# A change to a kernel

A Trainium2 kernel in raw Bass. Each change is traced through the code before it is run; then its result is given, and at the end why.

## The inputs

From the reference program:

~~~python
D_MODEL = 1024
BATCH = 1
SEQ = 256
DEPTH = 2
N_A = DEPTH // 2
N_B = DEPTH - N_A
D_FF = 2816
LRU_WIDTH = D_MODEL
LRU_BLOCKS = 4
LRU_BW = LRU_WIDTH // LRU_BLOCKS
CONV_W = 4
LRU_C = 8.0
N_HEADS = 16
HEAD_DIM = 64
D_ATTN = N_HEADS * HEAD_DIM
Q_BLOCK = 128
EPS = 1e-6
GRID_W = 64
CTX_LEN = 256
FOUR_GROUPS = 4
FOUR_GC = D_MODEL // 8
FOUR_WIDTH = FOUR_GROUPS * FOUR_GC
NA_HEADS = 8
NA_HEAD_DIM = D_MODEL // 16
NA_WIDTH = NA_HEADS * NA_HEAD_DIM
NA_WIN_ROWS = 8
NA_WIN_COLS = 16
POOL_SIZES = (2, 4, 8, 16)
POOL_GC = D_MODEL // len(POOL_SIZES)
MLP_HIDDEN = 4 * D_MODEL
N_MOD = 6
RMS_EPS = 1e-6
N_EVEN = (DEPTH + 1) // 2
N_ODD = DEPTH // 2
_drawn_inputs = setup_inputs
def setup_inputs(seed=0):
    out = dict(first_inputs(seed))
    for name, value in second_inputs(seed + 1).items():
        if name != "x":
            out[name + "_2"] = value
    return out
def setup_inputs(seed=0):
    import zlib
    import numpy as np
    out = dict(_drawn_inputs(seed))
    spreads = {}
    factors = {'ffn1_norm': 8.0,
     'mix_norm': 4.568,
     'a_b_r': 8.0,
     'a_b_i': 8.0,
     'kv_norm': 5.112,
     'k_norm': 8.0,
     'q_norm': 8.0,
     'ffn2_norm': 8.0,
     'norm1_g_2': 7.466,
     'norm2_g_2': 14.7,
     'q_norm_g_2': 24.853,
     'k_norm_g_2': 8.0,
     'rpb_2': 64.0,
     'pool_scale_2': 28.168}
    for name, (base, spread) in spreads.items():
        noise = np.random.default_rng([zlib.crc32(name.encode()), seed]).standard_normal(out[name].shape)
        drawn = base * np.exp(spread * noise) if base else spread * noise
        out[name] = __import__('jax').numpy.asarray(drawn.astype(out[name].dtype))
    for name, factor in factors.items():
        out[name] = (out[name] * factor).astype(out[name].dtype)
    return out
~~~

## The kernel

This version passes the check below. Parts that the changes do not touch are left out, as marked.

~~~python
from contextlib import ExitStack
import numpy as np
from concourse import bass, mybir
F32 = mybir.dt.float32
F32R = mybir.dt.float32r
ALU = mybir.AluOpType
ACT = mybir.ActivationFunctionType
AX_X = mybir.AxisListType.X
P = 128
D = 1024
T = 256
NC = D // P
FF = 2816
FFS = FF // P
MLP = 4096
MLS = MLP // P // 2
CONV = 4
HD = 64
EPS = 1e-6
# ... lines 20 to 23 left out
AHEAD = 6
FFU = 4 * FFS + 2
MODG = 6
# ... lines 27 to 30 left out
AT = {}
_n = 0
for _name, _count in PHASES:
    AT[_name] = _n
    _n += _count
UNITS = _n
# ... lines 37 to 39 left out
COL = {n: NC * i for i, n in enumerate(SMALL)}
# ... lines 41 to 44 left out
NSMALL = COL["kg"] + 4
CC = {"ident": 0, "ones": 128, "tri": 256, "headsum": 384, "stick": 512, "colmask": 896, "headbc": 960}
NCONST = CC["headbc"] + NC * P
NLATE = 1024 + 2 * P
# ... lines 49 to 62 stand in the diff
STEPS = {"ffn0": 0, "ffn1": FFS, "ffn2": 2 * FFS, "ffn3": 3 * FFS, "mlp0": 4 * FFS, "mlp1": 4 * FFS + MLS}
class Signals:
    def __init__(self, sem):
# ... lines 66 to 76 left out
        self.operand_hi = sem("operand_hi")
        self.operand_ready = sem("operand_ready")
# ... lines 79 to 81 left out
        self.pool_sum = sem("pool_sum")
        self.ssq_ready = sem("ssq_ready")
        self.ms_psum = sem("ms_psum")
        self.ms_ready = sem("ms_ready")
        self.root_ready = sem("root_ready")
# ... lines 87 to 92 stand in the diff
        self.cond_silu = sem("cond_silu")
        self.cond_hi_ready = sem("cond_hi_ready")
        self.cond_ready = sem("cond_ready")
# ... lines 96 to 147 left out
        self.dft3 = sem("dft3")
        self.pool_norm = sem("pool_norm")
        self.pool_u = sem("pool_u")
        self.pool_turned = sem("pool_turned")
        self.pool_tok = sem("pool_tok")
        self.pooled = sem("pooled")
        self.tab_ready = sem("tab_ready")
        self.na_z = sem("na_z")
        self.na_s = sem("na_s")
        self.na_max = sem("na_max")
        self.na_e = sem("na_e")
        self.na_p = sem("na_p")
# ... lines 160 to 162 left out
def build(nc, stream, x_in, ctx_in, small, consts, late, poolmat, tab, out):
    with ExitStack() as es:
# ... lines 165 to 169 left out
        x_t = sb("x", NC * T)
        u_hi_t = sb("u_hi", NC * 2 * T, F32R)
        u_lo_t = sb("u_lo", NC * 2 * T, F32R)
# ... lines 173 to 175 left out
        rstd = sb("rstd", T)
# ... lines 177 to 181 left out
        buf = [sb(f"buf{n}", 2048) for n in range(5)]
        buf5 = sb("buf5", NC * (T + CONV - 1))
        psum = es.enter_context(nc.psum_tensor("psum", [P, 8, 512], F32))
        x = x_t[:, :].rearrange("p (k t) -> p k t", k=NC)
        u_hi = u_hi_t[:, :].rearrange("p (k t) -> p k t", k=NC)
        u_lo = u_lo_t[:, :].rearrange("p (k t) -> p k t", k=NC)
        u_hif = u_hi_t[:, :].bitcast(F32).rearrange("p (k t) -> p k t", k=NC)
# ... lines 189 to 195 left out
        t2, sil, h32 = buf5[:, 0:512], buf5[:, 512:768], buf5[:, 768:1280]
        mod_rows = buf5[0:4, 1280:1792]
        ms, root_t = nrm[:, 0:512], nrm[:, 512:1024]
# ... lines 199 to 204 left out
        ident, ones, tri = (cst[:, CC[n]:CC[n] + P] for n in ("ident", "ones", "tri"))
# ... lines 206 to 213 left out
        def ty(name, k=0, n=1):
            return tiny[:, TY[name] + k:TY[name] + k + n]
        def part(l, n, k=None, c=0):
            if k is None:
                return mod[:, l, NC * n:NC * (n + 1), c]
            return mod[:, l, NC * n + k, c:c + 1]
        def half(b):
            return slice(b * 512, (b + 1) * 512)
        def bank2(b):
            return psum[:, b, :].rearrange("p (k t) -> p k t", k=2)
        def over2(row):
            return row.unsqueeze(1).broadcast_to([P, 2, T])
        def sem(name):
            return es.enter_context(nc.semaphore(name))
        S = Signals(sem)
# ... lines 229 to 232 left out
        def _(sp):
# ... lines 234 to 237 left out
            for pair in range(RING // 2):
                load(pair, stream[pair])
                if pair == 0:
                    sp.dma_start(x_t[:, :], x_in).then_inc(S.x_in, 16)
                if pair == 1:
                    sp.dma_start(cst[:, 0:CC["tri"]], consts[:, 0:CC["tri"]]).then_inc(S.consts_in, 16)
            with sp.Fori(1, UNITS // RING) as i:
                for slot in range(RING // 2):
                    sp.wait_ge(S.lo_ready, RING * i + 2 * slot + 2 - RING)
                    load(slot, stream[i * (RING // 2) + slot])
            sp.wait_ge(S.out_done, 4 * 16)
        @block.gpsimd
# ... lines 250 to 262 stand in the diff
            for n, name in enumerate(NORMS):
                if name == "ctx":
                    pool.dma_start(buf[3][:, :], ctx_in).then_inc(S.ctx_in, 16)
                if name == "woe":
                    pool.wait_ge(S.acc_ready, 4 * ACC["ffn3"] + 4)
# ... lines 268 to 278 left out
        def _(act):
            sc = nc.scalar
            nxt = [0]
            def split_hi(c, i=0):
                slot = c % RING
                act.wait_ge(raw_landed[slot // 2], 16 * (c // RING + 1 + i))
                if c >= RING or not isinstance(i, int):
                    act.wait_ge(S.unit_used, RING * i + c - RING + 2)
                u = slice(slot * UNIT, (slot + 1) * UNIT)
                sc.activation(w_hi[:, u], raw[:, u], ACT.Copy).then_inc(S.hi_ready, 1)
            def pump_to(last):
                while nxt[0] <= min(last, UNITS - 1):
                    split_hi(nxt[0])
                    nxt[0] += 1
            def x_updated(name, b):
                if name == "start":
                    act.wait_ge(S.x_in, 16)
                    act.wait_ge(S.params_in, 16)
                else:
                    act.wait_ge(S.acc_read, 4 * RD[name] + b + 1)
            def square(n, src, b):
                if b == 0 and n:
                    act.wait_ge(S.ms_psum, n)
                sc.activation(buf[4][:, half(b)], src[:, half(b)], ACT.Square).then_inc(S.sq_ready, 1)
            def root(n):
                act.wait_ge(S.ms_ready, n + 1)
                sc.activation(root_t[:, 0:T], ms[:, 0:T], ACT.Sqrt).then_inc(S.root_ready, 1)
            def gain_operand(gain, name, norm=True, early=0):
                for b in range(4):
                    x_updated(name, b)
                    for k in (2 * b, 2 * b + 1):
                        sc.activation(u_hi[:, k, 0:T], x[:, k, :], ACT.Identity, scale=col(gain, k))\
                          .then_inc(S.operand_hi, 1)
# ... lines 312 to 316 left out
            def norm_only(name):
                for b in range(4):
                    x_updated(name, b)
                    square(NRM[name], x_t, b)
                root(NRM[name])
            def normed_operand(n, shift):
                for k in range(NC):
                    act.wait_ge(S.full_ready, NC * n + k + 1)
                    sc.activation(u_hi[:, k, 0:T], ck(buf[3])[:, k, :], ACT.Identity, bias=shift(k))\
                      .then_inc(S.operand_hi, 1)
            def swiglu(name):
                c0, h0, g0 = AT[name], STEPS[name], MODG * int(name[3])
                def copy_rows(g):
# ... lines 330 to 332 left out
                    sc.activation(mod_rows, psum[0:4, 6, :], ACT.Copy).then_inc(S.mod_copied, 1)
                def hidden(j, par, c, i=0, n_units=4, rows=None):
                    act.wait_ge(S.up_scaled, h0 + j + 1)
                    sc.activation(sil, t2[:, 0:T], ACT.Silu).then_inc(S.gated, 1)
                    for n in range(min(n_units, 2)):
                        split_hi(c + n, i)
                    act.wait_ge(S.hid_f32, h0 + j + 1)
                    sc.activation(hid_hi[:, par, 0:T], h32[:, 0:T], ACT.Copy).then_inc(S.hid_hi_ready, 1)
                    if rows is not None:
                        copy_rows(rows)
                    for n in range(2, n_units):
                        split_hi(c + n, i)
                pump_to(c0 + 7)
                with act.Fori(0, (FFS - 2) // 4) as i:
                    for s in range(4):
                        hidden(4 * i + s, s % 2, c0 + 8 + 4 * s, 2 * i, rows=g0 + i if s == 1 else None)
                hidden(FFS - 2, 0, c0 + FFU - 2)
                nxt[0] = c0 + FFU + 2
# ... lines 351 to 377 stand in the diff
                    sc.activation(buf[4][:, half(b)], t[:, half(b)], ACT.Square).then_inc(S.head_sq, 1)
            def head_root(name, w):
                act.wait_ge(S.head_ms, HN[name] + 1)
                sc.activation(root_t[0:16, 0:w], ms[0:16, 0:w], ACT.Sqrt).then_inc(S.head_root, 1)
            act.wait_ge(S.params_in, 16)
            sc.activation(ty("cond", n=16), col("cond", n=16), ACT.Silu).then_inc(S.cond_silu, 1)
            act.wait_ge(S.cond_silu, 1)
            sc.activation(cond[:, :, 0:2], ty("cond", n=16).rearrange("p (k c) -> p k c", c=2), ACT.Copy).then_inc(S.cond_hi_ready, 1)
            act.wait_ge(S.lam_abs, 1)
            sc.activation(ty("e", n=NC), ty("negabs", n=NC), ACT.Exp).then_inc(S.lam_exp, 1)
            pump_to(1)
            for b in range(4):
                x_updated("start", b)
                for k in (2 * b, 2 * b + 1):
                    sc.activation(u_hi[:, k, 0:T], x[:, k, :], ACT.Identity, scale=col("ffn1_0", k))\
                      .then_inc(S.operand_hi, 1)
# ... lines 394 to 422 left out
            act.wait_ge(S.ms_psum, NRM["ffn0"] + 1)
            act.wait_ge(S.gates_read, NC)
            for k in range(NC):
                sc.activation(tn[:, k, :], r[:, k, :], ACT.Tanh, scale=ty("sp8", k)).then_inc(S.lru_tanh, 1)
# ... lines 427 to 429 left out
            for k in range(NC):
                sc.activation(r[:, k, :], r[:, k, :], ACT.Exp, scale=ty("nsp8", k)).then_inc(S.lru_decay, 1)
# ... lines 432 to 437 left out
            def y_hi(b):
                act.wait_ge(S.lru_y, b + 1)
                sc.activation(u_hi[:, 2 * b:2 * b + 2, 0:T], ck(buf[1])[:, 2 * b:2 * b + 2, :], ACT.Copy)\
                  .then_inc(S.operand_hi, 2)
# ... lines 442 to 460 left out
            act.wait_ge(S.ms_psum, NRM["ffn1"] + 1)
# ... lines 462 to 471 left out
            act.wait_ge(S.ms_ready, NRM["ctx"] + 1)
            sc.activation(root_t[:, T:2 * T], ms[:, T:2 * T], ACT.Sqrt).then_inc(S.root_ready, 1)
# ... lines 474 to 481 left out
            act.wait_ge(S.ms_psum, NRM["ffn2"] + 1)
# ... lines 483 to 485 left out
            def decay_terms(g):
# ... lines 487 to 492 left out
                sc.activation(d, d, ACT.Exp, scale=-1.0).then_inc(S.e_ready, 1)
                act.wait_ge(S.e_ready, g + 1)
                sc.activation(d, d, ACT.Ln, bias=1.0).then_inc(S.l_ready, 1)
            sc.preload_act_table_set("natural_log_exp_and_others")
            decay_terms(0)
            for g in range(NC + 1):
# ... lines 499 to 504 left out
                if g:
                    act.wait_ge(S.o_ready, g)
                    sc.activation(u_hi[:, g - 1, 0:T], psum[:, 4 + 2 * ((g - 1) % 2), 0:T], ACT.Copy)\
                      .then_inc(S.operand_hi, 1)
# ... lines 509 to 515 left out
            act.wait_ge(S.ms_psum, NRM["ffn3"] + 1)
# ... lines 517 to 523 left out
            for g in range(4):
# ... lines 525 to 534 left out
                sc.activation(hid_hi[:, g % 2, 0:T], psum[:, 6, 0:T], ACT.Copy).then_inc(S.mixed_hi, 1)
                act.wait_ge(S.dft3, g + 1)
                sc.activation(u_hi[:, g, 0:T], psum[:, 7, 0:T], ACT.Copy).then_inc(S.operand_hi, 1)
# ... lines 538 to 543 left out
            def na_turn(n):
# ... lines 545 to 548 left out
                dst = pt[h % 2].rearrange("p (k q) -> p k q", k=4)[:, :, qt * P:(qt + 1) * P]
                sc.activation(dst, psum[:, 2 + qt, :].rearrange("p (k q) -> p k q", k=4), ACT.Copy)\
                  .then_inc(S.na_tout, 1)
            def na_hi(m):
                act.wait_ge(S.na_o, 2 * m + 2)
                sc.activation(u_hi[:, 4 + m, 0:T], psum[:, 4 + m % 2, 0:T], ACT.Copy).then_inc(S.operand_hi, 1)
            na_exp(0)
            for n in range(16):
                if n < 15:
                    na_exp(n + 1)
                na_turn(n)
                if n < 5:
                    pump_to(AT["woe"] + n)
                if n % 4 == 0 and n:
# ... lines 563 to 572 stand in the diff
                    for k in (2 * step, 2 * step + 1):
                        act.wait_ge(S.pool_norm, k + 1)
                        sc.activation(v[:, k, :], v[:, k, :], ACT.Identity, bias=part(1, 0, k)).then_inc(S.pool_u, 1)
                if 1 <= step < 5:
                    g = step - 1
                    act.wait_ge(S.pool_turned, g + 1)
                    sc.activation(buf[1][:, half(g)], psum[:, 4 + g, :], ACT.Copy).then_inc(S.pool_tok, 1)
                if 2 <= step < 6:
                    g = step - 2
# ... lines 582 to 592 stand in the diff
                act.dma_start(out[:, half(b)], x_t[:, half(b)]).then_inc(S.out_done, 16)
        @block.vector
        def _(dve):
            ve = nc.vector
            nxt = [0]
# ... lines 598 to 602 left out
            def split_lo(c, i=0):
                dve.wait_ge(S.hi_ready, RING * i + c + 1)
                u = slice((c % RING) * UNIT, (c % RING + 1) * UNIT)
                ve.tensor_tensor(w_lo[:, u], raw[:, u], w_hi[:, u].bitcast(F32), ALU.subtract).then_inc(S.lo_ready, 1)
            def pump_to(last):
                while nxt[0] <= min(last, UNITS - 1):
                    split_lo(nxt[0])
                    nxt[0] += 1
            def acc_ready(name, b):
                dve.wait_ge(S.acc_ready, 4 * ACC[name] + b + 1)
            def inverse_root(m, r, y):
                link(ve.reciprocal(y, r))
                link(ve.scalar_tensor_tensor(r, y, -0.5, m, ALU.mult, ALU.mult))
                link(ve.tensor_tensor(r, r, y, ALU.mult))
                return ve.scalar_tensor_tensor(y, r, 1.5, y, ALU.add, ALU.mult)
# ... lines 618 to 624 stand in the diff
            def update_x(name, coef=None, banks=range(4)):
                for b in banks:
                    acc_ready(name, b)
                    if coef is None or isinstance(coef, float):
                        ins = ve.scalar_tensor_tensor(x_t[:, half(b)], psum[:, b, :], coef or 1.0, x_t[:, half(b)],
                                                      ALU.mult, ALU.add)
                    else:
                        for k in (2 * b, 2 * b + 1):
                            ins = ve.scalar_tensor_tensor(x[:, k, :], bank2(b)[:, k % 2, :], coef(k), x[:, k, :],
                                                          ALU.mult, ALU.add)
                    ins.then_inc(S.acc_read, 1)
            def gain_operand_lo(op, gain, first=0, end=NC):
                for k in range(first, end):
                    dve.wait_ge(S.operand_hi, NC * OPS[op] + k + 1)
                    ve.scalar_tensor_tensor(u_lo[:, k, 0:T], x[:, k, :], col(gain, k), u_hif[:, k, 0:T],
                                            ALU.mult, ALU.subtract).then_inc(S.operand_ready, 1)
            def update_and_operand(name, op, gain, coef):
                for b in range(5):
                    if b < 4:
                        acc_ready(name, b)
                        ve.scalar_tensor_tensor(x_t[:, half(b)], psum[:, b, :], coef, x_t[:, half(b)],
                                                ALU.mult, ALU.add).then_inc(S.acc_read, 1)
                    if b:
                        for k in (2 * b - 2, 2 * b - 1):
# ... lines 649 to 654 stand in the diff
                    if b < 4:
                        for k in (2 * b, 2 * b + 1):
                            ve.scalar_tensor_tensor(v[:, k, :], x[:, k, :], gain(k), rstd[:, :], ALU.mult, ALU.mult)\
                              .then_inc(S.full_ready, 1)
                    if b:
                        for k in (2 * b - 2, 2 * b - 1):
                            dve.wait_ge(S.operand_hi, NC * OPS[op] + k + 1)
                            ve.scalar_tensor_tensor(u_lo[:, k, 0:T], v[:, k, :], shift(k), u_hif[:, k, 0:T],
                                                    ALU.add, ALU.subtract).then_inc(S.operand_ready, 1)
            def swiglu(name):
                c0, h0, g0 = AT[name], STEPS[name], MODG * int(name[3])
                l, j0 = int(name[3]) // 2, 4 * MODG * (int(name[3]) % 2)
                def hidden(j, par, c, i=0, n_units=4):
                    dve.wait_ge(S.up_ready, h0 + j + 1)
                    ve.tensor_tensor(t2.rearrange("p (k t) -> p k t", k=2), bank2(4 + par), over2(rstd[:, :]),
                                     ALU.mult).then_inc(S.up_scaled, 1)
                    if n_units:
                        split_lo(c, i)
                    dve.wait_ge(S.gated, h0 + j + 1)
                    ve.tensor_tensor(h32[:, 0:T], sil, t2[:, T:2 * T], ALU.mult).then_inc(S.hid_f32, 1)
                    if n_units > 1:
                        split_lo(c + 1, i)
                    dve.wait_ge(S.hid_hi_ready, h0 + j + 1)
                    ve.tensor_tensor(hid_lo[:, par, 0:T], h32[:, 0:T], hid_hif[:, par, 0:T], ALU.subtract)\
                      .then_inc(S.hid_ready, 1)
                    for n in range(2, n_units):
                        split_lo(c + n, i)
# ... lines 682 to 694 left out
            def modulation(l, j, g):
                dve.wait_ge(S.mod_turned, g + 1)
                where = bass.ds(j, 4) if not isinstance(j, int) else slice(j, j + 4)
                ve.tensor_reduce(mod[:, l, where, :], psum[:, 7, 0:16].rearrange("p (m t c) -> p m c t", m=4, t=2),
                                 AX_X, ALU.add).then_inc(S.mod_read, 1)
            def modulation_bias(l):
                dve.wait_ge(S.mod_read, 2 * MODG * (l + 1))
                bias = prm[:, COL["bmod"] + 48 * l:COL["bmod"] + 48 * (l + 1)].unsqueeze(2).broadcast_to([P, 48, 2])
                link(ve.tensor_tensor(mod[:, l, :, :], mod[:, l, :, :], bias, ALU.add))
            def scale_gain(dst, l, n, gain, c=0):
# ... lines 705 to 733 stand in the diff
                dve.wait_ge(S.head_sum, n + 1)
                ve.tensor_scalar(ms[0:16, 0:w], psum[0:16, HEAD_BANK[name], 0:w], 1.0 / HD, EPS, ALU.mult, ALU.add)\
                  .then_inc(S.head_ms, 1)
                dve.wait_ge(S.head_root, n + 1)
                inverse_root(ms[0:16, 0:w], root_t[0:16, 0:w], head_rs[0:16, 0:w]).then_inc(S.head_rs, 1)
                for b in range(chunks * w // 512):
                    dve.wait_ge(S.head_bc, HNP[name] + b + 1)
                    ve.scalar_tensor_tensor(t[:, half(b)], t[:, half(b)], col(gain), psum[:, b0 + b, :],
# ... lines 742 to 749 left out
            ve.tensor_scalar(ty("negabs", n=NC), ty("negabs", n=NC), -1.0, None, ALU.mult).then_inc(S.lam_abs, 1)
# ... lines 751 to 773 left out
            ve.tensor_scalar(ty("sp8", n=NC), poly, 8.0, None, ALU.mult).then_inc(S.lam_ready, 1)
            ve.tensor_scalar(ty("nsp8", n=NC), poly, -8.0, None, ALU.mult).then_inc(S.lam_ready, 1)
# ... lines 776 to 781 left out
            def xc_lo(b):
                dve.wait_ge(S.xc_hi, b + 1)
                ve.tensor_tensor(u_lo[:, 2 * b:2 * b + 2, T:2 * T], xc[:, 2 * b:2 * b + 2, :],
                                 u_hif[:, 2 * b:2 * b + 2, T:2 * T], ALU.subtract).then_inc(S.xc_lo, 1)
            for b in range(4):
                base = 2 * (CONV - 1) * b
                for tap in range(1, CONV):
                    for kk in range(2):
# ... lines 790 to 794 left out
                        ve.scalar_tensor_tensor(xc[:, k, :], pad[:, k, tap:tap + T], col(f"cw{tap}", k), xc[:, k, :],
                                                ALU.mult, ALU.add).then_inc(S.conv_tap, 1)
# ... lines 797 to 805 left out
            def mult_square(b):
# ... lines 807 to 809 left out
                ve.scalar_tensor_tensor(buf[4][:, half(b)], buf[0][:, half(b)], 1.0, buf[4][:, half(b)],
                                        ALU.add, ALU.mult).then_inc(S.lru_m2, 1)
# ... lines 812 to 826 left out
            def y_lo(b):
                dve.wait_ge(S.operand_hi, NC * OPS["y"] + 2 * b + 2)
                ve.tensor_tensor(u_lo[:, 2 * b:2 * b + 2, 0:T], ck(buf[1])[:, 2 * b:2 * b + 2, :],
                                 u_hif[:, 2 * b:2 * b + 2, 0:T], ALU.subtract).then_inc(S.operand_ready, 2)
# ... lines 831 to 878 left out
            dve.wait_ge(S.ms_psum, NRM["ctx"] + 1)
            ve.tensor_scalar(ms[:, T:2 * T], psum[:, 7, 0:T], 1.0 / D, EPS, ALU.mult, ALU.add).then_inc(S.ms_ready, 1)
# ... lines 881 to 885 left out
            dve.wait_ge(S.root_ready, NRM["ctx"] + 1)
# ... lines 887 to 892 left out
                    ins = ve.tensor_scalar(ck(buf[3])[:, k, :], ck(buf[3])[:, k, :], ty("Gc", k), part(0, 0, k, 1),
                                           ALU.mult, ALU.add)
                ins.then_inc(S.ctx_full, 1)
            for b in range(4):
                dve.wait_ge(S.ctx_hi, b + 1)
                ve.tensor_tensor(u_lo[:, 2 * b:2 * b + 2, T:2 * T], ck(buf[3])[:, 2 * b:2 * b + 2, :],
                                 u_hif[:, 2 * b:2 * b + 2, T:2 * T], ALU.subtract).then_inc(S.ctx_lo, 1)
# ... lines 900 to 918 left out
            def softplus(g):
                dve.wait_ge(S.l_ready, g + 1)
                d = sp_slots[g % 2]
                ve.scalar_tensor_tensor(d, z_slots[g % 4], 0.0, d, ALU.max, ALU.add).then_inc(S.sp_ready, 1)
# ... lines 923 to 925 left out
            for g in range(NC + 1):
                if g:
                    dve.wait_ge(S.cum_ready, g)
                    z, b = by_head(z_slots[(g - 1) % 4]), 4 + 2 * ((g - 1) % 2)
                    ve.tensor_tensor(z, z, psum[:, b:b + 2, 0:STICK], ALU.subtract).then_inc(S.w_arg, 1)
# ... lines 931 to 934 left out
                if g:
                    dve.wait_ge(S.operand_hi, NC * OPS["att"] + g)
                    ve.tensor_tensor(u_lo[:, g - 1, 0:T], psum[:, b, 0:T], u_hif[:, g - 1, 0:T], ALU.subtract)\
                      .then_inc(S.operand_ready, 1)
# ... lines 939 to 950 left out
            link(ve.tensor_tensor(ty("Gp", n=NC), part(1, 2), col("pscale", n=NC), ALU.mult))
# ... lines 952 to 975 left out
            for g in range(4):
# ... lines 977 to 979 left out
                dve.wait_ge(S.operand_hi, NC * OPS["mixed"] + g + 1)
                ve.tensor_tensor(u_lo[:, g, 0:T], psum[:, 7, 0:T], u_hif[:, g, 0:T], ALU.subtract)\
                  .then_inc(S.operand_ready, 1)
# ... lines 983 to 989 left out
            def na_scores(n):
# ... lines 991 to 1004 left out
                link(ve.tensor_reduce(ty("na", a), s, AX_X, ALU.max))
                ve.tensor_scalar(ty("na", a + 1), ty("na", a), -1.0, None, ALU.mult).then_inc(S.na_max, 1)
            def na_normalise(n):
# ... lines 1008 to 1010 left out
                ve.tensor_scalar(s, s, ty("na", a + 3), None, ALU.mult).then_inc(S.na_p, 1)
            def na_lo(m):
                dve.wait_ge(S.operand_hi, NC * OPS["mixed"] + 4 + m + 1)
                ve.tensor_tensor(u_lo[:, 4 + m, 0:T], psum[:, 4 + m % 2, 0:T], u_hif[:, 4 + m, 0:T],
                                 ALU.subtract).then_inc(S.operand_ready, 1)
            na_scores(0)
            na_scores(1)
            for n in range(16):
# ... lines 1019 to 1021 left out
                if 1 <= n < 6:
                    pump_to(AT["woe"] + n - 1)
                if n == 3:
                    mask_table(1)
                if n % 4 == 1 and n > 4:
# ... lines 1027 to 1038 stand in the diff
            for g in range(5):
                if g < 4:
                    dve.wait_ge(S.operand_hi, NC * OPS["pooled"] + 2 * g + 2)
                    ve.tensor_tensor(u_lo[:, 2 * g:2 * g + 2, 0:T], bank2(4 + g), u_hif[:, 2 * g:2 * g + 2, 0:T],
# ... lines 1043 to 1051 stand in the diff
        def _(pe):
            te = nc.tensor
            def unit_ready(c, i=0):
                pe.wait_ge(S.lo_ready, RING * i + c + 1)
            def operand(name, k):
# ... lines 1057 to 1075 stand in the diff
                    pe.wait_ge(S.mod_read, MODG * (int(name[3]) + 1))
                te.matmul(psum[:, 7, 0:T], ones, buf[4][:, 0:T], start=True, stop=True).then_inc(S.ms_psum, 1)
            def product(dst, c, at, hi, lo, first, last):
                w = slice((c % RING) * UNIT + at, (c % RING) * UNIT + at + P)
                ins = te.matmul(dst, w_hi[:, w], hi, start=first, stop=False, skip_group_check=True)
                if begun[0] != c:
                    ins.then_inc(S.unit_used, 1)
                    begun[0] = c
# ... lines 1084 to 1095 stand in the diff
                for n in range(NC):
                    if free and n % 2 == 0:
                        free(n // 2)
                    ins = product(bank2(b0 + n // 2)[:, n % 2, :], c, n * P, hi, lo, first and n % 2 == 0, last)
                    if last and n % 2:
                        ins.then_inc(S.acc_ready, 1)
            def project(name, op, b0, free=None, hooks={}, first=0, end=NC, unit0=None):
                for k in range(first, end):
# ... lines 1104 to 1139 left out
            def up(c, i, j, par, h0, op=None, between=lambda: None):
                if not isinstance(j, int) or j >= 2:
                    pe.wait_ge(S.up_scaled, h0 + j - 1)
                all_k(c, i, bank2(4 + par)[:, 0, :], op)
                between()
                all_k(c + 1, i, bank2(4 + par)[:, 1, :]).then_inc(S.up_ready, 1)
            def swiglu(name, norm):
                c0, h0, g0 = AT[name], STEPS[name], MODG * int(name[3])
                def down(j, par, c, i=0, first=False, last=False):
                    pe.wait_ge(S.hid_ready, h0 + j + 1)
# ... lines 1150 to 1156 left out
                pe.wait_ge(S.ms_ready, NRM[norm] + 1)
                down(0, 0, c0 + 8, first=True)
                with pe.Fori(0, (FFS - 2) // 4) as i:
                    for s in range(4):
                        j, c = 2 + 4 * i + s, c0 + 9 + 4 * s
                        up(c, 2 * i, j, s % 2, h0)
                        modulate(c + 2, 2 * i, s, g0 + i + 1)
                        if s == 0:
                            turn_modulation()
                        down(j - 1, 1 - s % 2, c + 3, 2 * i)
                down(FFS - 1, 1, c0 + FFU - 1, last=True)
# ... lines 1168 to 1187 stand in the diff
                b = HEAD_BANK[name]
                free()
                if name == "k":
                    pe.wait_ge(S.mixer_consts_in, 16)
                for m in range(chunks):
                    pe.wait_ge(S.head_sq, HNP[name] + (m * w) // 512 + 1)
                    ins = te.matmul(psum[0:16, b, 0:w], headsum[:, m, :], sq[:, m * w:(m + 1) * w],
# ... lines 1195 to 1209 left out
            pe.wait_ge(S.ms_ready, NRM["ffn0"] + 1)
# ... lines 1211 to 1233 left out
            pe.wait_ge(S.ms_ready, NRM["ffn1"] + 1)
# ... lines 1235 to 1247 left out
            pe.wait_ge(S.ms_ready, NRM["ffn2"] + 1)
# ... lines 1249 to 1275 left out
            def attend(g):
                pe.wait_ge(S.w_ready, g + 1)
                for h in range(2):
                    p0, f = HD * h, (2 * g + h) * HD
                    w = z_slots[g % 4][:, h * STICK:(h + 1) * STICK]
                    dst = psum[p0:p0 + HD, 4 + 2 * (g % 2), 0:T]
# ... lines 1282 to 1397 left out
            for n in range(16):
                if n < 13:
                    na_scores(n + 3)
                na_turn(n)
                if n % 2 == 0 and n:
# ... lines 1403 to 1410 stand in the diff
                    g = step
                    pe.wait_ge(S.pool_u, 2 * g + 2)
                    if g == 3:
                        pe.wait_ge(S.ms_ready, NRM["mlp0"] + 1)
                    for qt in range(2):
                        for kk in range(2):
                            ins = te.transpose(psum[:, 4 + g, (2 * qt + kk) * P:(2 * qt + kk + 1) * P],
                                               ck(buf[3])[:, 2 * g + kk, qt * P:(qt + 1) * P], ident)
                    ins.then_inc(S.pool_turned, 1)
                if 1 <= step < 5:
# ... lines 1421 to 1424 left out
                    for kk in range(2):
                        for qt in range(2):
                            tok = buf[1][:, g * 512 + (2 * qt + kk) * P:g * 512 + (2 * qt + kk + 1) * P]
                            ins = te.matmul(bank2(4 + g)[:, kk, :], tok, buf[2][:, (4 * qt + g) * T:(4 * qt + g + 1) * T],
                                            start=kk == 0 and qt == 0, stop=qt == 1, skip_group_check=True)
                    ins.then_inc(S.pooled, 1)
                if step >= 2:
                    g = step - 2
# ... lines 1433 to 1443 stand in the diff
        return m.reshape(-1, P, D)
    def n_out(m):
        return m.reshape(NC, P, -1, P).transpose(2, 1, 0, 3).reshape(-1, P, D)
# ... lines 1447 to 1452 left out
        l, c0 = f // 2, AT[f"ffn{f}"]
# ... lines 1454 to 1465 left out
        c0 = AT[name]
# ... lines 1467 to 1565 left out
~~~

## The check

Each version is built for the chip and then run in the instruction-level simulator with its race detector on. The run must end, and the outputs must be finite and agree with the reference within bounds. A version can fail by a data race, a semaphore race, a deadlock, NaN or inf, wrong values, a read of memory that it has not written, or a refusal by the build. The simulator fills memory that was never written with NaN and refuses most reads of bytes that still belong to an earlier tile.

## Change 1, to the kernel above

~~~diff
--- before.py
+++ after.py
@@ -49,14 +49,15 @@
 STICK = T + P
 TABW = 4 * 6 * HD
 TY = {n: NC * i for i, n in enumerate(["cond", "cond2", "negabs", "e", "den", "q", "q2", "poly", "sp8", "nsp8", "relu",
-                                       "G1", "Gc", "G2", "H1", "H2", "Gp", "na", "na_rest"])}
+                                       "G1", "Gc", "G2", "H1", "H2", "Gp", "s", "na", "na_rest"])}
 OPS = {n: i for i, n in enumerate("ffn0 mix0 y ffn1 kv ffn2 mix1 att ffn3 even mixed mlp0 pooled mlp1".split())}
 ACC = {n: i for i, n in enumerate("ffn0 rec r i gate wout ffn1 k v ffn2 q wo ffn3 fq2 k2 v2 woe mlp0 pool mlp1".split())}
 RD = {n: i for i, n in enumerate("ffn0 rec gate wout ffn1 k v ffn2 q wo ffn3 fq2 k2 v2 woe mlp0 pool mlp1".split())}
 NORMS = "start ffn0 wout ffn1 ctx ffn2 wo ffn3 woe mlp0 pool".split()
 NRM = {n: i for i, n in enumerate(NORMS)}
-NORM_BANK = {"pool": 4}
-PE_SUMS = NORMS[7:]
+PE_SUMS = ["ffn3", "mlp0"]
+POOL_SUMS = {n: i for i, n in enumerate(n for n in NORMS if n not in PE_SUMS)}
+TS = T + 2
 HN = {"k": 0, "q": 1, "q2": 2, "k2": 3}
 HNP = {"k": 0, "q": 4, "q2": 8, "k2": 10}
 HEAD_BANK = {"k": 0, "q": 4, "q2": 4, "k2": 5}
@@ -87,6 +88,9 @@
         self.up_ready = sem("up_ready")
         self.up_scaled = sem("up_scaled")
         self.gated = sem("gated")
+        self.relu_done = sem("relu_done")
+        self.shift_hi = sem("shift_hi")
+        self.shift_lo = sem("shift_lo")
         self.hid_f32 = sem("hid_f32")
         self.hid_hi_ready = sem("hid_hi_ready")
         self.hid_ready = sem("hid_ready")
@@ -250,13 +254,14 @@
         def _(pool):
             gp = nc.gpsimd
             def sum_squares(n):
+                m = POOL_SUMS[NORMS[n]]
                 for b in range(1, 4):
                     pool.wait_ge(S.sq_ready, 4 * n + b + 1)
                     if b > 1:
-                        pool.wait_ge(S.pool_sum, 3 * n + b - 1)
+                        pool.wait_ge(S.pool_sum, 3 * m + b - 1)
                     a = buf[4][:, half(0)]
                     gp.tensor_tensor(a, a, buf[4][:, half(b)], ALU.add).then_inc(S.pool_sum, 1)
-                pool.wait_ge(S.pool_sum, 3 * n + 3)
+                pool.wait_ge(S.pool_sum, 3 * m + 3)
                 gp.tensor_tensor(buf[4][:, 0:T], buf[4][:, 0:T], buf[4][:, T:2 * T], ALU.add).then_inc(S.ssq_ready, 1)
             pool.wait_ge(S.hi_ready, 4)
             pool.dma_start(cst[:, CC["tri"]:], consts[:, CC["tri"]:]).then_inc(S.mixer_consts_in, 16)
@@ -351,27 +356,38 @@
                 pump_to(c0 + FFU + 3)
                 hidden(FFS - 1, 1, None, n_units=0, rows=g0 + MODG - 1)
                 pump_to(c0 + FFU - 1 + AHEAD)
+            def shift_operand(l):
+                sc.activation(u_hi[:, :, T:TS], part(l, 3).unsqueeze(2).broadcast_to([P, NC, 2]), ACT.Copy)\
+                  .then_inc(S.shift_hi, 1)
+            def mlp_operand(name, gain, b):
+                x_updated(name, b)
+                for k in (2 * b, 2 * b + 1):
+                    sc.activation(u_hi[:, k, 0:T], x[:, k, :], ACT.Identity, scale=ty(gain, k)).then_inc(S.operand_hi, 1)
+                square(NRM[name], x_t, b)
             def sqrelu(name):
                 c0, h0 = AT[name], STEPS[name]
-                assert nxt[0] == c0 + AHEAD
-                def hidden(j, par):
+                assert nxt[0] == c0 + AHEAD + 2
+                last = min(c0 + 4 * MLS + AHEAD, UNITS)
+                def split(c, i):
+                    if not isinstance(i, int) or c < last:
+                        split_hi(c, i)
+                def hidden(j, par, c, i=0):
+                    act.wait_ge(S.up_scaled, h0 + j + 1)
+                    for n in range(2):
+                        h = t2[:, n * T:(n + 1) * T]
+                        ins = sc.activation(h, h, ACT.Relu, bias=ty("s", n))
+                    ins.then_inc(S.relu_done, 1)
+                    split(c, i)
                     act.wait_ge(S.hid_f32, h0 + j + 1)
                     sc.activation(hid_hi[:, par, :], h32, ACT.Copy).then_inc(S.hid_hi_ready, 1)
-                pump_to(c0 + 1 + AHEAD)
+                    for n in range(1, 4):
+                        split(c + n, i)
                 with act.Fori(0, (MLS - 2) // 2) as i:
                     for s in range(2):
-                        c = c0 + 2 + 4 * s + AHEAD
-                        split_hi(c, i)
-                        split_hi(c + 1, i)
-                        hidden(2 * i + s, s)
-                        split_hi(c + 2, i)
-                        split_hi(c + 3, i)
-                nxt[0] = c0 + 4 * MLS - 6 + AHEAD
-                pump_to(c0 + 4 * MLS - 5 + AHEAD)
-                hidden(MLS - 2, 0)
-                pump_to(c0 + 4 * MLS - 3 + AHEAD)
-                hidden(MLS - 1, 1)
-                pump_to(c0 + 4 * MLS - 1 + AHEAD)
+                        hidden(2 * i + s, s, c0 + 2 + 4 * s + AHEAD, i)
+                hidden(MLS - 2, 0, c0 + 4 * MLS - 6 + AHEAD)
+                hidden(MLS - 1, 1, c0 + 4 * MLS - 2 + AHEAD)
+                nxt[0] = last
             def head_norm(name, t, pieces, w):
                 for b in range(pieces):
                     act.wait_ge(S.acc_read, 4 * RD["fq2" if name == "q2" else name] + b + 1 + (2 if name == "q2" else 0))
@@ -563,10 +579,14 @@
                     na_hi(n // 4 - 1)
             na_hi(3)
             pump_to(AT["mlp0"] + AHEAD - 1)
-            norm_only("woe")
-            normed_operand(1, lambda k: part(0, 3, k))
+            shift_operand(0)
+            for b in range(4):
+                mlp_operand("woe", "G2", b)
+            pump_to(AT["mlp0"] + AHEAD + 1)
+            root(NRM["woe"])
             sqrelu("mlp0")
             norm_only("mlp0")
+            shift_operand(1)
             v = ck(buf[3])
             for step in range(7):
                 if step < 4:
@@ -582,11 +602,9 @@
                     act.wait_ge(S.pooled, g + 1)
                     sc.activation(u_hi[:, 2 * g:2 * g + 2, 0:T], bank2(4 + g), ACT.Copy).then_inc(S.operand_hi, 2)
                 if step >= 3:
-                    x_updated("pool", step - 3)
-                    square(NRM["pool"], x_t, step - 3)
-            pump_to(AT["mlp1"] + AHEAD - 1)
+                    mlp_operand("pool", "H2", step - 3)
+            pump_to(AT["mlp1"] + AHEAD + 1)
             root(NRM["pool"])
-            normed_operand(2, lambda k: part(1, 3, k))
             sqrelu("mlp1")
             for b in range(4):
                 act.wait_ge(S.acc_read, 4 * RD["mlp1"] + b + 1)
@@ -618,7 +636,7 @@
             def rms(name):
                 n = NRM[name]
                 dve.wait_ge(S.ms_psum, n + 1)
-                ve.tensor_scalar(ms[:, 0:T], psum[:, NORM_BANK.get(name, 7), 0:T], 1.0 / D, EPS, ALU.mult, ALU.add)\
+                ve.tensor_scalar(ms[:, 0:T], psum[:, 7, 0:T], 1.0 / D, EPS, ALU.mult, ALU.add)\
                   .then_inc(S.ms_ready, 1)
                 dve.wait_ge(S.root_ready, n + 1)
                 link(inverse_root(ms[:, 0:T], root_t[:, 0:T], rstd[:, :]))
@@ -649,6 +667,15 @@
                             dve.wait_ge(S.operand_hi, NC * OPS[op] + k + 1)
                             ve.scalar_tensor_tensor(u_lo[:, k, 0:T], x[:, k, :], col(gain, k), u_hif[:, k, 0:T],
                                                     ALU.mult, ALU.subtract).then_inc(S.operand_ready, 1)
+            def shift_operand(l):
+                dve.wait_ge(S.shift_hi, l + 1)
+                ve.tensor_tensor(u_lo[:, :, T:TS], part(l, 3).unsqueeze(2).broadcast_to([P, NC, 2]),
+                                 u_hif[:, :, T:TS], ALU.subtract).then_inc(S.shift_lo, 1)
+            def mlp_operand(op, gain, b):
+                for k in (2 * b, 2 * b + 1):
+                    dve.wait_ge(S.operand_hi, NC * OPS[op] + k + 1)
+                    ve.scalar_tensor_tensor(u_lo[:, k, 0:T], x[:, k, :], ty(gain, k), u_hif[:, k, 0:T],
+                                            ALU.mult, ALU.subtract).then_inc(S.operand_ready, 1)
             def normed_operand(op, gain, shift):
                 v = ck(buf[3])
                 for b in range(5):
@@ -705,29 +732,28 @@
                 link(ve.scalar_tensor_tensor(ty(dst, n=NC), part(l, n, c=c), 1.0, col(gain, n=NC), ALU.add, ALU.mult))
             def sqrelu(name):
                 c0, h0 = AT[name], STEPS[name]
-                assert nxt[0] == c0 + AHEAD
-                def hidden(j, par, c, i=0, last_step=False):
+                assert nxt[0] == c0 + AHEAD + 2
+                def hidden(j, par, c, i=0):
                     dve.wait_ge(S.up_ready, h0 + j + 1)
-                    ve.tensor_scalar(t2, psum[:, 4 + par, :], 0.0, None, ALU.max).then_inc(S.up_scaled, 1)
-                    dve.wait_ge(S.up_scaled, h0 + j + 1)
+                    ve.tensor_copy(ty("s", n=2).unsqueeze(2), psum[:, 4 + 2 * par:6 + 2 * par, T:T + 1])
+                    ve.tensor_tensor(t2.rearrange("p (k t) -> p k t", k=2), psum[:, 4 + 2 * par:6 + 2 * par, 0:T],
+                                     over2(rstd[:, :]), ALU.mult).then_inc(S.up_scaled, 1)
+                    split(c, i)
+                    dve.wait_ge(S.relu_done, h0 - STEPS["mlp0"] + j + 1)
                     ve.tensor_tensor(h32, t2, t2, ALU.mult).then_inc(S.hid_f32, 1)
-                    if not last_step:
-                        split(c, i)
-                        split(c + 1, i)
                     dve.wait_ge(S.hid_hi_ready, h0 + j + 1)
                     ve.tensor_tensor(hid_lo[:, par, :], h32, hid_hif[:, par, :], ALU.subtract).then_inc(S.hid_ready, 1)
-                    for n in range(0 if last_step else 2, 4):
+                    for n in range(1, 4):
                         split(c + n, i)
                 last = min(c0 + 4 * MLS + AHEAD, UNITS)
                 def split(c, i):
                     if not isinstance(i, int) or c < last:
                         split_lo(c, i)
-                pump_to(c0 + 1 + AHEAD)
                 with dve.Fori(0, (MLS - 2) // 2) as i:
                     for s in range(2):
                         hidden(2 * i + s, s, c0 + 2 + 4 * s + AHEAD, i)
                 hidden(MLS - 2, 0, c0 + 4 * MLS - 6 + AHEAD)
-                hidden(MLS - 1, 1, c0 + 4 * MLS - 2 + AHEAD, last_step=True)
+                hidden(MLS - 1, 1, c0 + 4 * MLS - 2 + AHEAD)
                 nxt[0] = last
             def head_norm(name, t, chunks, w, gain, b0):
                 n = HN[name]
@@ -1027,12 +1053,18 @@
                     na_lo(n // 4 - 1)
             na_lo(3)
             pump_to(AT["mlp0"] + AHEAD - 1)
-            update_x("woe", lambda k: part(0, 2, k))
+            shift_operand(0)
+            for b in range(5):
+                if b < 4:
+                    update_x("woe", lambda k: part(0, 2, k), [b])
+                if b:
+                    mlp_operand("mlp0", "G2", b - 1)
+            pump_to(AT["mlp0"] + AHEAD + 1)
             rms("woe")
-            normed_operand("mlp0", lambda k: ty("G2", k), lambda k: part(0, 3, k))
             sqrelu("mlp0")
             update_x("mlp0", lambda k: part(0, 5, k))
             rms("mlp0")
+            shift_operand(1)
             for k in range(NC):
                 ve.scalar_tensor_tensor(ck(buf[3])[:, k, :], x[:, k, :], ty("H1", k), rstd[:, :], ALU.mult, ALU.mult)\
                   .then_inc(S.pool_norm, 1)
@@ -1043,9 +1075,11 @@
                                      ALU.subtract).then_inc(S.operand_ready, 2)
                 if g:
                     update_x("pool", lambda k: ty("Gp", k), [g - 1])
-            pump_to(AT["mlp1"] + AHEAD - 1)
+                if g > 1:
+                    mlp_operand("mlp1", "H2", g - 2)
+            mlp_operand("mlp1", "H2", 3)
+            pump_to(AT["mlp1"] + AHEAD + 1)
             rms("pool")
-            normed_operand("mlp1", lambda k: ty("H2", k), lambda k: part(1, 3, k))
             sqrelu("mlp1")
             update_x("mlp1", lambda k: part(1, 5, k))
         @block.tensor
@@ -1057,19 +1091,18 @@
                 pe.wait_ge(S.operand_ready, NC * OPS[name] + k + 1)
             def read(name, b):
                 pe.wait_ge(S.acc_read, 4 * RD[name] + b + 1)
-            def norm_sum(name, first=0, end=NC):
+            def norm_sum(name):
                 n = NRM[name]
                 if name in PE_SUMS:
                     if name == "ffn3":
                         pe.wait_ge(S.mod_read, 4 * MODG)
-                    for k in range(first, end):
+                    for k in range(NC):
                         pe.wait_ge(S.sq_ready, 4 * n + k // 2 + 1)
-                        ins = te.matmul(psum[:, NORM_BANK.get(name, 7), 0:T], ones, buf[4][:, k * T:(k + 1) * T], start=k == 0,
+                        ins = te.matmul(psum[:, 7, 0:T], ones, buf[4][:, k * T:(k + 1) * T], start=k == 0,
                                         stop=k == NC - 1)
-                    if end == NC:
-                        ins.then_inc(S.ms_psum, 1)
+                    ins.then_inc(S.ms_psum, 1)
                     return
-                pe.wait_ge(S.ssq_ready, n + 1)
+                pe.wait_ge(S.ssq_ready, POOL_SUMS[name] + 1)
                 if n == 0:
                     pe.wait_ge(S.consts_in, 16)
                 if name[:3] == "ffn":
@@ -1084,12 +1117,12 @@
                 te.matmul(dst, w_hi[:, w], lo, start=False, stop=False, skip_group_check=True)
                 return te.matmul(dst, w_lo[:, w], hi, start=False, stop=last, skip_group_check=True)
             begun = [-1]
-            def all_k(c, i, dst, op=None):
+            def all_k(c, i, dst, op=None, w=T):
                 unit_ready(c, i)
                 for k in range(NC):
                     if op:
                         operand(op, k)
-                    ins = product(dst, c, k * P, u_hi[:, k, 0:T], u_lo[:, k, 0:T], k == 0, k == NC - 1)
+                    ins = product(dst, c, k * P, u_hi[:, k, 0:w], u_lo[:, k, 0:w], k == 0, k == NC - 1)
                 return ins
             def one_k(c, i, hi, lo, b0, first, last, free=None):
                 unit_ready(c, i)
@@ -1168,20 +1201,28 @@
                 pe.wait_ge(S.mod_copied, g0 + MODG)
                 pe.wait_ge(S.mod_read, g0 + MODG - 1)
                 turn_modulation()
-            def sqrelu(name):
+            def sqrelu(name, norm):
                 c0, h0 = AT[name], STEPS[name]
+                def up_pair(c, i, j, par, op=None, between=lambda: None):
+                    if not isinstance(j, int) or j >= 2:
+                        pe.wait_ge(S.up_scaled, h0 + j - 1)
+                    all_k(c, i, psum[:, 4 + 2 * par, 0:TS], op, TS)
+                    between()
+                    all_k(c + 1, i, psum[:, 5 + 2 * par, 0:TS], w=TS).then_inc(S.up_ready, 1)
                 def down(j, par, c, i=0, first=False, last=False):
                     pe.wait_ge(S.hid_ready, h0 + j + 1)
                     for n in range(2):
                         one_k(c + n, i, hid_hi[:, par, n * T:(n + 1) * T], hid_lo[:, par, n * T:(n + 1) * T], 0,
                               first and n == 0, last and n == 1)
-                up(c0, 0, 0, 0, h0, name)
-                up(c0 + 2, 0, 1, 1, h0)
+                pe.wait_ge(S.shift_lo, 1 if name == "mlp0" else 2)
+                up_pair(c0, 0, 0, 0, name, between=lambda: norm_sum(norm))
+                pe.wait_ge(S.ms_ready, NRM[norm] + 1)
+                up_pair(c0 + 2, 0, 1, 1)
                 down(0, 0, c0 + 4, first=True)
                 with pe.Fori(0, (MLS - 2) // 2) as i:
                     for s in range(2):
                         j, c = 2 + 2 * i + s, c0 + 6 + 4 * s
-                        up(c, i, j, s, h0)
+                        up_pair(c, i, j, s)
                         down(j - 1, 1 - s, c + 2, i)
                 down(MLS - 1, 1, c0 + 4 * MLS - 2, last=True)
             def head_sums(name, sq, chunks, w, free):
@@ -1403,8 +1444,7 @@
                     na_attend(n // 2 - 1)
             na_attend(7)
             project("woe", "mixed", 0)
-            norm_sum("woe")
-            sqrelu("mlp0")
+            sqrelu("mlp0", "woe")
             norm_sum("mlp0")
             for step in range(6):
                 if step < 4:
@@ -1433,11 +1473,8 @@
                     operand("pooled", 2 * g + 1)
                     if g == 0:
                         read("mlp0", 3)
-                    if g == 3:
-                        norm_sum("pool", 0, 4)
                     diagonal_block("pool", g, 0, 0)
-            norm_sum("pool", 4)
-            sqrelu("mlp1")
+            sqrelu("mlp1", "pool")
 def weight_stream(w):
     units = np.zeros((UNITS, P, UNIT), np.float32)
     def k_in(m):
~~~

### Trace

1. Hunks in order.
- TY gains "s". PE_SUMS shrinks to ffn3 and mlp0. POOL_SUMS numbers the other norms. TS = 258.
- New semaphores: relu_done, shift_hi, shift_lo.
- GpSimd sum_squares counts pool_sum by m.
- ACT: shift_operand (u_hi columns 256:258), mlp_operand (u_hi, operand_hi, squares in buf[4]), and sqrelu with Relu in place on t2, bias ty("s").
- ACT main: normed_operand goes; mlp_operand runs before mlp0 and inside the pool step loop.
- DVE rms always reads bank 7. New shift_operand and mlp_operand (u_lo, operand_ready). sqrelu copies column T and scales by rstd.
- DVE main: mlp_operand runs inside the woe loop and inside the pool loop `for g in range(5)`.
- PE: norm_sum loses its range, all_k gets a width, and up_pair uses banks 4,5 and 6,7. norm_sum moves between the first two up products.

2. Sums of squares. NORMS gives start 0 … wo 6, ffn3 7, woe 8, mlp0 9, pool 10, so POOL_SUMS has woe 7 and pool 8. GpSimd waits `sq_ready, 4 * n + b + 1` with the full index and `pool_sum, 3 * m + ...` with the compact one. PE waits `ssq_ready, POOL_SUMS[name] + 1`. For woe that is 8, the eighth GpSimd sum. The loop part that calls sum_squares is left out (268 to 278); nothing is concluded from it.

3. Does norm_sum in bank 7 meet up_pair? Step j = 0 uses banks 4 and 5; norm_sum writes 7 between its two products. Then `pe.wait_ge(S.ms_ready, NRM[norm] + 1)` stands before j = 1 writes 6 and 7, and ms_ready is raised by DVE's read of bank 7. That closes it. Each output is 258 fp32 = 1032 bytes, inside a 2 KiB bank, one group per bank.

4. The bank turn. up_pair for j = 2 waits up_scaled at h0 + 1, raised by the DVE multiply of j = 0, which follows the column-T copy in that FIFO queue. For j = 15 the wait is h0 + 14, step 13 scaled, the same parity. Closed.

5. ty("s") and t2. DVE writes s, then t2, and raises up_scaled. ACT waits up_scaled h0 + j + 1, runs Relu over both halves and raises relu_done. DVE waits `relu_done, h0 - STEPS["mlp0"] + j + 1`: 1 to 16 in mlp0, 17 to 32 in mlp1, matching one increment per step. Only after that wait does DVE reach the next write of s. h32 is rewritten only after hid_hi_ready. The algebra holds: W(G·x)·rstd + W·shift, then relu and square.

6. Weight pump. The strides give RING = 8. split_hi(c) waits unit_used c − 6, meaning unit c − 7 has begun. The pump to c0 + 7 needs unit c0 begun; PE begins it on operand 0, which both engines supply before pumping. In step j the split of c0 + 8 + 4j needs unit c0 + 4j + 1, the second of down(j − 1); the fourth needs c0 + 4j + 4, the first of down(j), after hid_ready. The last, j = 15, splits 68 and 69 of 70, needing units 61 and 62. No cycle.

7. Shift columns. ACT writes u_hi[:, :, 256:258] and raises shift_hi; DVE subtracts and raises shift_lo; PE waits 1 or 2. For l = 1 the ACT write follows root("mlp0"), whose ms_ready depends on PE's norm_sum after every mlp0 up product. Closed for the printed users of those columns.

8. mlp_operand before mlp0. ACT writes chunks 2b, 2b+1 of u_hi after acc_read of woe bank b. In the last k of project, banks 1 to 3 still read chunk 7, yet chunks 6 and 7 are rewritten only at b = 3. operand_hi and operand_ready receive eight "mixed" increments before any "mlp0" increment, so the counts agree.

9. mlp_operand in the pool loop. Is the cumulative count still in OPS order? Let B = NC * OPS["pooled"]; mlp1 is the next entry, so its waits begin at B + 9. ACT by step, with `if 2 <= step < 6` raising 2 for pooled group step − 2, and `if step >= 3` running mlp_operand("pool", "H2", step − 3), which raises 2:
- step 2: pooled 0, B + 2.
- step 3: pooled 1, B + 4; then mlp1 pair 0, B + 6.
- step 4: pooled 2, B + 8; mlp1 pair 1, B + 10.
- step 5: pooled 3, B + 12; mlp1 pair 2, B + 14.
- step 6: mlp1 pair 3, B + 16.
The two operands interleave on one counter. Removed code only squared there, and its normed_operand followed the loop.

10. DVE at g = 2 waits `S.operand_hi, NC * OPS["pooled"] + 2 * g + 2` = B + 6. That value is reached by mlp1 pair 0, before ACT's copy of pooled group 2. DVE then reads u_hif[:, 4:6, 0:T] and bank 6. ACT writes u_hi[:, 4:6, 0:T] only in step 4, after a wait on `S.pooled, g + 1` = 3.

11. Does another wait order the two? Before g = 2, DVE waited for pooled 1 at B + 4 and for acc_ready of pool bank 0. That comes from PE's diagonal block 0, at PE step 2, after the pooled product of group 1 only. Group 2's product goes into bank 6 at PE step 3, later in the queue. Hence DVE's read of bank 6 is also not ordered after the matmuls that write it. The Trainium skill's PSUM page states that a TensorE write and a VectorE read of one bank and quadrant at once is an error that the hardware does not arbitrate.

12. Can the run stop before that? ACT's pair 0 needs acc_read of pool bank 0, which DVE gives at g = 1, before g = 2. PE's diagonal block 0 needs only B + 2 on operand_ready. So B + 6 is reached and DVE passes the wait with nothing behind it. No earlier stop appears in the printed lines.

13. The operand_ready side, briefly. DVE raises pooled 0, 1, 2 (6), then mlp1 pair 0 (8), then pooled 3 (10). PE's `operand("pooled", 7)` wants B + 8, which mlp1 pair 0 can meet, so diagonal block 3 may read u_lo[:, 6:8] unfinished. mlp1's own first wait, B + 9, is met by pair 1; the values shift but none is missing, so no deadlock results.

14. Weighing. The mlp0 half, the bank turns, the pump and the bias path close. The pool loop puts mlp1 increments among the pooled ones on a single counter, so the wait for pooled group 2 is met by another operand's increment. All operand_hi increments come from ACT in program order, so the expected report is missing order on memory (u_hi chunks 4 and 5, and bank 6) rather than an ambiguous semaphore. Wrong values could follow, but the detector should report first. Forecast: a data race.

Verdict before the run: it fails with a data race (chance of passing: 4 in 100).

### Result

The version failed with a data race.

~~~text
PsumBankConflict: PSUM bank conflict (core 0): DVE READ(psum) and the earlier PE WRITE(psum) both use PSUM bank 6, partitions 0-31, and nothing orders them: the earlier instruction is PE instruction #10772 and engine DVE is only synchronized with PE instructions through #10764.
Prior Instruction I-9630 :  PE Matmult out=[dt.float32@psum_set+3328:[[4096, 128], [1, 256]]] in=[dt.float32@buf2_set+1536:[[2048, 128], [1, 256]], dt.float32@buf1_set+1408:[[2048, 128], [1, 128]]] start_tensor_calc=False stop_tensor_calc=True tile_size=(128, 128) tile_position=(0, 0)  update:S[pooled]++1
Current Instruction I-3884 : DVE TensorTensor out=[dt.float32r@u_lo_set+2048:[[4096, 128], [512, 2], [1, 256]]] in=[dt.float32@psum_set+3072:[[4096, 128], [1, 512]], dt.float32@u_hi_set+2048:[[4096, 128], [512, 2], [1, 256]]] op=AluOpType.subtract  update:S[operand_ready]+=2
~~~

## Trying a fix

Steps 9 to 11 found this: the DVE subtract into u_lo chunks 4 and 5 reads bank 6 with PE known only through #10764, before #10772. A repair must finish all pooled increments before mlp1's; moving both mlp_operand calls after their loops also cures operand_ready (step 13).

~~~diff
--- before.py
+++ after.py
@@ -602,6 +602,6 @@
                     act.wait_ge(S.pooled, g + 1)
                     sc.activation(u_hi[:, 2 * g:2 * g + 2, 0:T], bank2(4 + g), ACT.Copy).then_inc(S.operand_hi, 2)
-                if step >= 3:
-                    mlp_operand("pool", "H2", step - 3)
+            for b in range(4):
+                mlp_operand("pool", "H2", b)
             pump_to(AT["mlp1"] + AHEAD + 1)
             root(NRM["pool"])
@@ -1076,7 +1076,6 @@
                 if g:
                     update_x("pool", lambda k: ty("Gp", k), [g - 1])
-                if g > 1:
-                    mlp_operand("mlp1", "H2", g - 2)
-            mlp_operand("mlp1", "H2", 3)
+            for b in range(4):
+                mlp_operand("mlp1", "H2", b)
             pump_to(AT["mlp1"] + AHEAD + 1)
             rms("pool")
~~~

Both counters now receive eight pooled increments before the first mlp1 increment, so each pooled wait counts its own group, and PE's diagonal blocks complete operands. ACT still waits acc_read of each pool bank, which DVE raises inside its loop, so no cycle appears. The mlp1 up products follow all reads of banks 4 to 7. The remaining risk is a second fault in mlp1, whose code is shared with mlp0, which evidently ran first; a pass is likely. Chance of passing: 90 in 100.

The patched version passed the check.

The run confirms that the order holds with both `mlp_operand` calls after their loops; the patched version was not run on a chip. The patch cures the fault but no longer interleaves `mlp_operand`, squares included, with the pool steps. Neither hunk was tested alone. The try's "must finish all pooled increments before mlp1's" is false: separate semaphores for the pooled pairs, one in place of each of the two counters, could keep the interleaving.

## Why change 1 failed

The deciding rule comes from the code: where the waits are computed from OPS, a cumulative count is sure to identify an operand only if the increments arrive in OPS order. Before change 1, `normed_operand` ran after the pool loop, so every pooled increment came first.

A chip could go wrong as well: the PSUM page says a TensorE write and a VectorE access to one bank and quadrant at the same time are not arbitrated, and u_hi chunks 4 and 5 could be stale.

The trace in hindsight. The cause was reached. Steps 9 to 11 decided it, and the run confirmed the missing order.

Step 13 has one false count: "mlp1's own first wait, B + 9, is met by pair 1". On operand_ready, by that step's own list, mlp1 pair 0 gives B + 8 and pooled 3 gives B + 10, so pooled 3 meets it. The second fault named there, at `operand("pooled", 7)`, follows from the printed waits, though the body of `diagonal_block` is left out and the failing run stopped earlier. The patched version lacks it.

Step 6's "the second of down(j − 1)" holds only from j = 1: for j = 0 unit c0 + 1 is the second of the first up pair, already begun by then, so its conclusion stands. Step 2 left the sum_squares calls open on unprinted lines, and step 7 covered only printed users.

To carry over. When a change places one operand's increments among another operand's on the same cumulative semaphore, list the increments in execution order and check which one meets each wait. If the order departs from the index table, a wait can pass on the wrong operand's increment.
